# Two-layer trunk: HGRN and S5, then attention, each with routed experts

A Trainium2 kernel in Tile, and a series of changes to it. Each change is traced through the code, then its result is given.

Layer 0 mixes HGRN and S5 branches and layer 1 runs attention; each layer ends in a router, sixteen expert tiles and up to `NOV` overflow tiles. Weights stream by DMA into 8 KiB-per-partition units of tag `u` (`NUNIT = 13`) and `rx`, and `hilo` splits them into high and low parts that `mm3` multiplies in three TensorE products accumulating in PSUM. Expert outputs are scaled on ScalarE and added into the DRAM tensor `self.yd` by accumulating indirect DMAs, which `scattered` chains four turns apart. Overflow tiles run under `tc.If(nov > o)`, each block prefetching weights and inputs for the next through `state`. Semaphores come from tracked tile accesses, apart from the edges that `after` adds and `declare_no_dep` drops by hand; a closing normalisation uses VectorE Newton steps.

## The inputs

The reference program's inputs, by name, type and shape:

~~~text
x: float32 [1, 512, 1024]
hgrn_lb_logits: float32 [3, 512]
ev_w_in: float32 [1, 1024, 2560]
ev_a_norm: float32 [1, 512]
ev_s5_a_re: float32 [1, 32, 64]
ev_s5_a_im: float32 [1, 32, 64]
ev_s5_log_dt: float32 [1, 32]
ev_s5_b_re: float32 [1, 32, 64, 16]
ev_s5_b_im: float32 [1, 32, 64, 16]
ev_s5_c_re: float32 [1, 32, 16, 64]
ev_s5_c_im: float32 [1, 32, 16, 64]
ev_s5_d: float32 [1, 512]
ev_s5_w_glu: float32 [1, 512, 1024]
ev_w_out: float32 [1, 1024, 1024]
od_w_in: float32 [1, 1024, 1536]
od_sinks: float32 [1, 8]
od_w_out: float32 [1, 1024, 1024]
ln1_g: float32 [2, 1024]
ln1_b: float32 [2, 1024]
moe_w_group: float32 [2, 1024, 4]
moe_b_group: float32 [2, 4]
moe_w_expert: float32 [2, 1024, 16]
moe_b_expert: float32 [2, 16]
moe_w_gate_up: float32 [2, 16, 1024, 512]
moe_w_down: float32 [2, 16, 256, 1024]
ln2_g: float32 [2, 1024]
ln2_b: float32 [2, 1024]
~~~

## The kernel

This version passes the check below. Parts that the changes do not touch are left out, as marked.

~~~python
from contextlib import ExitStack
from itertools import islice
import concourse.bass as bass
import concourse.tile as tile
from concourse import mybir
from concourse.masks import make_identity
F32 = mybir.dt.float32
F32R = mybir.dt.float32r
BF = mybir.dt.bfloat16
I32 = mybir.dt.int32
U8 = mybir.dt.uint8
AF = mybir.ActivationFunctionType
ALU = mybir.AluOpType
AX = mybir.AxisListType
PSUM = bass.MemoryType.PSUM
DRAM = bass.MemoryType.DRAM
MUL, ADD, SUB = ALU.mult, ALU.add, ALU.subtract
L = 512
D = 1024
KD = D // 128
NT = L // 128
ALPHA = 4.0 ** 0.25
NEXP = 16
NOV = 7
NTILE = NEXP + NOV
ORD = [4 * (i % 4) + i // 4 for i in range(NEXP)]
TURN = [ORD.index(e) for e in range(NEXP)] + list(range(NEXP, NTILE))
NUNIT = 13
AHEAD = 6
HGY = 7
PSP = ()
YB = 1, 2, 2, 5, 0
NTMP = 64
NPREP = 8
NTAB = 6
NFIRST = 4
SPT = 1
PRE = 3
NSP = 2
EARLY = 6
OUTP = False
XQ, HQ = 2, 0
QCS = 0, 1
QD0, QD1, WO0, WO1 = 3, 1.2, 44, 1.6
RINT = 12582912.0
ALL = slice(None)
def blk(i, n=128):
    return slice(i * n, (i + 1) * n)
def weave(main, *sides):
    wait = [0] * len(sides)
    done = [False] * len(sides)
    def poke(i):
        while wait[i] <= 0 and not done[i]:
            try:
                wait[i] = next(sides[i])
            except StopIteration:
                done[i] = True
# ... lines 58 to 64 left out
def run_all(gen):
    for _ in gen:
        pass
class Ops:
    def __init__(self, alloc):
        self.alloc, self.ops = alloc, []
    def __call__(self, fn, *ins, out=None):
        self.ops.append([fn, ins, out, None])
        return len(self.ops) - 1
# ... lines 74 to 95 left out
class Stream:
    def __init__(self, T):
        self.T, self.units, self.hl = T, [], {}
        self.nl = self.ns = self.inx = 0
        self.raw = {}
        self.ahead_split, self.ahead_load, self.limit = 3, 2, None
        self.pool = lambda c: False
    def add(self, load, extra=False):
        self.units.append((load, extra))
        return 2 * (len(self.units) - 1)
    def load_upto(self, u, extra=True):
        lim = len(self.units) if self.limit is None else self.limit
        while self.nl < min(u + 1, lim):
            load, can = self.units[self.nl]
            T = self.T
            ex = extra and can and T.rx is not None and self.inx < 4
            t = T.rx.tile([128, 2048], F32, name="rx") if ex else T.unit(F32)
            self.inx += ex
            load(t)
            self.raw[self.nl] = t, ex
            self.nl += 1
    def split_upto(self, c):
# ... lines 118 to 128 left out
    def get(self, c, ahead=None):
        self.split_upto(c + (self.ahead_split if ahead is None else ahead))
        t = self.hl.pop(c)
        return t[:, 0], t[:, 1]
class Trunk:
    def __init__(self, tc, ctx, ins, out, dbg=None):
        self.tc, self.nc, self.I, self.out, self.dbg = tc, tc.nc, ins, out, dbg or {}
        pool = lambda name, **k: ctx.enter_context(tc.tile_pool(name=name, **k))
# ... lines 137 to 141 left out
        self.st = Stream(self)
    def dump(self, name, ap):
        if name in self.dbg:
            self.nc.gpsimd.dma_start(self.dbg[name], ap)
    def acc(self):
        return self.ps.tile([128, 512], F32, name="acc", bufs=4)
    def sd(self):
        return self.ps.tile([128, 512], F32, name="sd", bufs=2)
    def tp(self):
        return self.ps.tile([128, 512], F32, name="tp", bufs=2)
    def unit(self, dt):
        return self.up.tile([128, 2048], dt, name="u")
    def unit4(self, dt=F32R):
        return self.unit(dt).rearrange("p (k t) -> p k t", k=4)
    def hilo(self, src, hi, lo, pool=False):
        self.nc.scalar.copy(hi, src)
        (self.nc.gpsimd if pool else self.nc.vector).tensor_sub(lo, src, hi)
    def mm3(self, ps, ah, al, bh, bl, start, stop):
        nc = self.nc
        nc.tensor.matmul(ps, ah, bh, start=start, stop=False)
        nc.tensor.matmul(ps, ah, bl, start=False, stop=False)
        nc.tensor.matmul(ps, al, bh, start=False, stop=stop)
    def transpose4(self, src, h, step=False):
        tp = self.tp()
        for j in range(4):
            s = slice(512 * h + j, 512 * h + 512, 4) if step else blk(4 * h + j)
            self.nc.tensor.transpose(tp[:, blk(j)], src[:, s], self.idf)
        return tp.rearrange("p (j t) -> p j t", j=4)
    def consts(self):
        nc, c = self.nc, self.cst
        self.idf = c.tile([128, 128], F32, name="idf")
        make_identity(nc, self.idf)
        self.eps_ln = c.tile([128, 1], F32, name="epsln")
        nc.vector.memset(self.eps_ln, 1e-5)
        self.eps_rms = c.tile([128, 1], F32, name="epsrms")
        nc.vector.memset(self.eps_rms, 1e-6)
        self.x1d = self.dr.tile([L, D], F32, name="x1d")
        self.x2d = self.dr.tile([L, D], F32, name="x2d")
        self.yd = self.dr.tile([L, D], F32, name="yd")
    def consts2(self):
        nc, c = self.nc, self.cst
        self.lt = c.tile([128, 128], BF, name="lt")
        self.iof = c.tile([128, 128], F32, name="iof")
        f = c.tile([128, 128], F32, name="ltf")
# ... lines 186 to 189 left out
        self.onesf = c.tile([128, 128], F32, name="onesf")
        nc.gpsimd.memset(self.onesf, 1.0)
        self.ones = c.tile([128, 128], BF, name="ones")
# ... lines 193 to 195 left out
        iop = c.tile([128, 1], F32, name="iop")
        nc.gpsimd.iota(iop, pattern=[[0, 1]], base=0, channel_multiplier=1,
                       allow_small_or_imprecise_dtypes=True)
        bid = c.tile([128, 4], F32, name="bid")
        nc.gpsimd.iota(bid, pattern=[[128, 4]], base=-8192, channel_multiplier=0,
                       allow_small_or_imprecise_dtypes=True)
        self.b128 = c.tile([128, 4], F32, name="b128")
        nc.gpsimd.tensor_scalar(self.b128, bid, 8192.0, None, op0=ADD)
        self.Q = c.tile([128, 8, 5], BF, name="Q")
        nc.gpsimd.tensor_copy(self.Q[:, :, 0], iop.to_broadcast([128, 8]))
        nc.gpsimd.tensor_copy(self.Q[:, :, 1].rearrange("p (a k) -> p a k", k=2), bid.unsqueeze(2).to_broadcast([128, 4, 2]))
        self.io16 = c.tile([128, 4, 4], F32, name="io16")
        nc.gpsimd.tensor_copy(self.io16, self.iof[:, 0:4].unsqueeze(1).to_broadcast([128, 4, 4]))
        self.rm8 = c.tile([128, 16, 8], F32, name="rm8")
        nc.gpsimd.memset(self.rm8, 1.0)
        nc.gpsimd.memset(self.rm8[:, :, 0:1], 0.0)
        self.one16 = c.tile([128, 16], F32, name="one16")
        nc.gpsimd.memset(self.one16, 1.0)
    def lnparams(self, g, b, q):
        nc = self.nc
        gt = self.mo.tile([128, D], F32, name="lng", bufs=1)
        bt = self.mo.tile([128, D], F32, name="lnb", bufs=1)
# ... lines 218 to 220 left out
    def rsqrt_steps(self, z, var, n, pool, eps=1e-5, of=1):
        V = self.nc.vector
        t = lambda nm, dt=F32: pool.tile([128, n], dt, name="rq" + nm, bufs=4)
        h, m, y = t("h"), t("m"), t("i", I32)
        if of == 1:
            V.tensor_scalar(h, var, eps, 0.5, op0=ADD, op1=MUL)
        else:
            V.tensor_scalar(h, var, 0.5 / of, 0.5 * eps, op0=MUL, op1=ADD)
        yield 1
        V.tensor_scalar(y, h.bitcast(I32), -0.5, float(0x5f3759df - 0x400000 - 0x80000000), op0=MUL, op1=ADD)
        y = y.bitcast(F32)
        for i in range(3):
            yield 1
            if n == 1 and self.fuse:
                V.scalar_tensor_tensor(m, y, h, y, op0=MUL, op1=MUL)
            else:
                V.tensor_mul(m, y, y)
                yield 1
                V.tensor_mul(m, m, h)
            yield 1
            V.scalar_tensor_tensor(z, m, -1.5, y, op0=ADD, op1=MUL)
            y = z
    def rsqrt(self, var, n, pool, eps=1e-5):
        z = pool.tile([128, n], F32, name="rqy", bufs=4)
        run_all(self.rsqrt_steps(z, var, n, pool, eps))
        return z
    def ln_stats(self, st, r, h):
        self.nc.vector.bn_stats(st[:, h, :], r[:, blk(h, 512)])
    def ln_center(self, r, mean):
        self.nc.vector.scalar_tensor_tensor(r, r, mean, self.lnp[0], op0=SUB, op1=MUL)
# ... lines 251 to 253 left out
        def rows4(w, r0, c0, n=4, cols=512):
            def f(t):
                self.wq.dma_start(t.rearrange("p (k f) -> p k f", k=n),
                             w[r0:r0 + n * 128, c0:c0 + cols].rearrange("(k p) f -> p k f", p=128))
            return f
        c = self.c = {}
        def group(name, w, c0):
            c[name] = st.add(rows4(w, 0, c0))
            st.add(rows4(w, 512, c0))
# ... lines 263 to 278 left out
            def rows(w, r0, n):
                def f(t):
                    self.wq.dma_start(t.rearrange("p (k f) -> p k f", k=n),
                                      w[r0:r0 + n * 128, :].rearrange("(p k) f -> p k f", k=n))
                st.add(f, extra=True)
# ... lines 284 to 294 left out
            def f(t):
                v = t.rearrange("p (k m f) -> p k m f", k=4, m=2)
                for m in range(2):
                    sp.dma_start(v[:, :, m, :], I["od_w_in"][0][u * 512:(u + 1) * 512, 768 * m + 512:768 * m + 768]
                                 .rearrange("(k p) f -> p k f", p=128))
# ... lines 300 to 306 left out
            def f(t):
                v = t.rearrange("p (k f) -> p k f", k=4)
                for b in range(2):
                    r0 = m * 512 + b * 256
                    sp.dma_start(v[b * 64:(b + 1) * 64], I["od_w_out"][0][r0:r0 + 256, blk(h, 512)].rearrange("(i p) f -> p i f", p=64))
# ... lines 312 to 316 left out
    def xk(self, k, s):
        return self.xh[k // 4][:, k % 4, s], self.xl[k // 4][:, k % 4, s]
    def chunk(self, c, ahead=None):
        hi, lo = self.st.get(c, ahead)
        f = lambda t: t.rearrange("p (k f) -> p k f", k=2)
        return f(hi), f(lo)
# ... lines 323 to 346 left out
    def new_xT(self):
        self.xh = [self.unit4() for _ in range(2)]
        self.xl = [self.unit4() for _ in range(2)]
    def put_xT(self, src, tt):
        for h in range(2):
            self.hilo(self.transpose4(src, h), self.xh[h][:, :, blk(tt)], self.xl[h][:, :, blk(tt)])
    def even(self, x):
        nc, tc, I = self.nc, self.tc, self.I
        with ExitStack() as es:
            pj = es.enter_context(tc.tile_pool(name="pj", bufs=1))
            e5 = es.enter_context(ExitStack())
            self.s5 = e5.enter_context(tc.tile_pool(name="s5", bufs=1))
            self.new_xT()
# ... lines 360 to 371 left out
            V = pj.tile([128, NT, 512], F32, name="V")
            U = pj.tile([128, 16, 4, 2, 16], F32, name="U")
            F = pj.tile([128, 4, 512], F32, name="F")
            Q = pj.tile([128, 4, 512], F32, name="Q")
            G = pj.tile([128, NT, 512], F32, name="G")
# ... lines 377 to 386 left out
            def values():
                ac = [self.acc() for _ in range(4)]
                def mm(j, W, k):
                    ah, al = self.xk(k, blk(j))
                    self.mm3(ac[j], ah, al, W[0][:, k % 2], W[1][:, k % 2], k == 0, k == 7)
                self.put_xT(rows[0], 0)
                W = [self.chunk(c["v"] + i, 1 - i) for i in range(2)]
# ... lines 394 to 400 left out
                for i in range(2, 4):
                    W = self.chunk(c["v"] + i)
# ... lines 403 to 415 left out
            def put_u(j, a):
                nc.scalar.copy(U[:, :, j].rearrange("c r g n -> c g r n"),
                               a.rearrange("c (g r n) -> c g r n", g=2, n=16))
# ... lines 419 to 429 left out
            def side():
                yield from self.s5_batches(U, tabs)
                yield from self.glu_prep(U)
            weave(main(), side())
            e5.close()
            self.hg = es.enter_context(tc.tile_pool(name="hg", bufs=1))
# ... lines 436 to 440 left out
    def hgrn_bounds(self, pj):
        nc, s5 = self.nc, self.s5
        V, lg = nc.vector, self.lbl
        mx = s5.tile([128, 4], F32, name="lbm")
# ... lines 445 to 451 left out
        lb = self.lb = s5.tile([128, 4], F32, name="lb")
        V.tensor_mul(lb, lg[:, 0, :], mx)
        om = self.om = s5.tile([128, 4], F32, name="lbo")
        V.tensor_scalar(om, lb, -1.0, 1.0, op0=MUL, op1=ADD)
        self.dec = pj.tile([128, 4, 8], F32, name="dec")
    def hgrn_f(self, F, Q, pj):
        nc, V = self.nc, self.nc.vector
        A, B = [self.unit(F32).rearrange("p (h t) -> p h t", h=4) for _ in range(2)]
# ... lines 460 to 480 left out
    def hgrn_main(self, V, G):
        nc, hg, I = self.nc, self.hg, self.I
        ng = hg.tile([128, 512], F32, name="ng")
        nc.gpsimd.dma_start(ng, I["ev_a_norm"].to_broadcast([128, 512]))
        cmf = hg.tile([128, 128], F32, name="cmf")
# ... lines 486 to 489 left out
        cm = hg.tile([128, 4, 128], U8, name="cm")
        nc.gpsimd.tensor_copy(cm, cmf.unsqueeze(1).to_broadcast([128, 4, 128]))
        atm, ktz = [], []
        for i in range(2):
            a = hg.tile([128, 4, 128], F32, name=f"atm{i}")
            nc.gpsimd.memset(a, 0.0)
            atm.append(a)
            k = hg.tile([128, 2, 4, 128], F32, name=f"ktz{i}")
            nc.gpsimd.memset(k, 0.0)
            ktz.append(k)
        zb = hg.tile([1, 512], BF, name="zb")
        nc.gpsimd.memset(zb, 0.0)
        S = []
        for h in range(4):
            z = hg.tile([128, 128], F32, name=f"S{h}", bufs=3)
            nc.gpsimd.memset(z, 0.0)
            S.append(z)
        ms = self.ms = hg.tile([128, NT, 4], F32, name="ms")
# ... lines 508 to 521 left out
        for tt in range(NT):
            k, a = ktz[tt % 2], atm[tt % 2]
            prev = []
            for hh in range(2):
# ... lines 526 to 530 left out
                for c in range(2):
                    for h in (2 * hh, 2 * hh + 1):
# ... lines 533 to 536 left out
                        ns = hg.tile([128, 128], F32, name=f"S{h}", bufs=3)
# ... lines 538 to 543 left out
            po = self.sd()
            nc.tensor.matmul(po, zb[:, 0:128], zb, start=True, stop=False)
            for h in range(4):
                nc.tensor.matmul(po[:, blk(h)], a[:, h, :], V[:, tt, blk(h)], start=False, stop=False)
            for c in range(2):
                for h in range(4):
                    t = tt * 128 + c * 64
                    nc.tensor.matmul(po[blk(c, 64), blk(h)], self.QD[:, h, t:t + 64], prev[h][c],
                                     start=False, stop=h == 3)
            nc.scalar.copy(V[:, tt, :], po)
            sq = hg.tile([128, 512], F32, name="sq", bufs=2)
            nc.scalar.activation(sq, po, AF.Square)
            nc.vector.reduce_sum(ms[:, tt, :], sq.rearrange("p (h v) -> p h v", h=4), axis=AX.X)
            nc.vector.tensor_mul(G[:, tt, :], G[:, tt, :], ng)
            yield 1
    def hgrn_out_prep(self, O):
        nc, hg = self.nc, self.hg
        msf = self.ms.rearrange("p a b -> p (a b)")
        nc.vector.tensor_scalar(msf, msf, 1.0 / 128, None, op0=MUL)
        self.rsm = self.rsqrt(msf, 16, hg, 1e-6).rearrange("p (a b) -> p a b", a=NT)
        self.yh, self.yl = self.unit4(), self.unit4()
# ... lines 565 to 578 left out
    def s5_first(self):
        nc, s5, I = self.nc, self.s5, self.I
        self.a16 = []
        for nm in ("re", "im"):
            t = s5.tile([16, 2, 64], F32, name="a" + nm)
            nc.sync.dma_start(t, I["ev_s5_a_" + nm][0].rearrange("(g r) p -> r g p", g=2))
            self.a16.append(t)
        self.ld = s5.tile([16, 2], F32, name="ld")
        nc.sync.dma_start(self.ld, I["ev_s5_log_dt"][0].rearrange("(g r) -> r g", g=2))
    def s5_loads(self):
# ... lines 589 to 591 left out
        for nm in ("re", "im"):
            t = s5.tile([128, 16, 16], F32, name="b" + nm)
# ... lines 594 to 597 left out
        for nm in ("re", "im"):
            cn = s5.tile([128, 2, 2, 64], F32, name="cn" + nm)
# ... lines 600 to 602 left out
        self.lgt = s5.tile([12, 128], F32, name="lblg")
        q.dma_start(self.lgt, I["hgrn_lb_logits"].rearrange("r (h k) -> (r h) k", h=4))
        self.dsk = s5.tile([128, 512], F32, name="dsk")
        q.dma_start(self.dsk, I["ev_s5_d"].to_broadcast([128, 512]))
    def s5_clear(self):
        G, s5 = self.nc.gpsimd, self.s5
        self.EPs = [[s5.tile([128, 4, 5, 2, 16], F32, name=f"EP{j}{i}") for i in range(2)] for j in range(2)]
        self.VT = [s5.tile([128, 4, 4, 2, 16], F32, name=f"VT{i}") for i in range(2)]
        self.MM = s5.tile([128, 4, 4, 32], F32, name="MM")
        self.R4 = s5.tile([128, 4, 128], F32, name="R4")
        self.H = [s5.tile([128, 4, 128], F32, name=f"H{i}") for i in range(2)]
        self.BB = [s5.tile([128, 16, 2, 16], F32, name=f"BB{i}") for i in range(2)]
# ... lines 615 to 618 left out
    def s5_consts(self):
        G, s5 = self.nc.gpsimd, self.s5
        self.dp = s5.tile([128, 16, 2, 16], F32, name="dp")
        G.tensor_copy(self.dp.rearrange("c r g n -> c g r n"), self.dsk.rearrange("c (g r n) -> c g r n", g=2, n=16))
        self.rm = s5.tile([128, 512], F32, name="dsk")
        G.memset(self.rm, 1.0)
        G.memset(self.rm.rearrange("p (c t) -> p c t", t=64)[:, :, 0:1], 0.0)
    def s5_transposes(self):
# ... lines 627 to 629 left out
        self.lbl = s5.tile([128, 3, 4], F32, name="lbl")
        nc.scalar.copy(self.lbl, tp[:, 64:76].rearrange("p (r h) -> p r h", r=3))
        self.C = []
        for i in range(2):
# ... lines 634 to 636 left out
            c = s5.tile([128, 16, 16], F32, name=f"c{i}")
            nc.scalar.copy(c, tp[:, :256].rearrange("p (r n) -> p r n", n=16))
            self.C.append(c)
    def s5_prep(self):
        nc, s5, I = self.nc, self.s5, self.I
        V = nc.vector
        lb16 = s5.tile([16, 2, 64], F32, name="dtb")
# ... lines 644 to 647 left out
        par = s5.tile([128, 3, 16], F32, name="par")
# ... lines 649 to 651 left out
        def kept():
            n[0] += 1
            return s5.tile([128, 16], F32, name=f"p{n[0]}")
        ops = Ops(lambda: s5.tile([128, 16], F32, name="ptmp", bufs=NTMP))
        def tt(a, b, op, out=None):
            return ops(lambda o, a, b: V.tensor_tensor(o, a, b, op=op), a, b, out=out)
        def ts(a, s1, s2=None, op0=MUL, op1=ADD, out=None):
            if s2 is None:
                return ops(lambda o, a: V.tensor_scalar(o, a, s1, None, op0=op0), a, out=out)
            return ops(lambda o, a: V.tensor_scalar(o, a, s1, s2, op0=op0, op1=op1), a, out=out)
        def stt(a, s, b, op0, op1, out=None):
            return ops(lambda o, a, b: V.scalar_tensor_tensor(o, a, s, b, op0=op0, op1=op1), a, b, out=out)
        def rint(a, scale, off=0.0):
            if off:
                a, scale = ts(a, scale, off), 1.0
            return ts(ts(a, scale, RINT), -RINT, None, op0=ADD)
# ... lines 668 to 703 left out
        def cmul(a, b, o=(None, None)):
            return (tt(tt(a[0], b[0], MUL), tt(a[1], b[1], MUL), SUB, o[0]),
                    tt(tt(a[0], b[1], MUL), tt(a[1], b[0], MUL), ADD, o[1]))
        def square(a, o=(None, None)):
            x, y, xy = tt(a[0], a[0], MUL), tt(a[1], a[1], MUL), tt(a[0], a[1], MUL)
            f = ts(tt(x, y, ADD), -1.0, 2.0)
            return tt(tt(x, y, SUB), f, MUL, o[0]), stt(xy, 2.0, f, MUL, MUL, o[1])
        self.pw = [s5.tile([128, 16, 4], F32, name=f"pw{i}") for i in range(2)]
# ... lines 712 to 732 left out
    def s5_inner(self):
# ... lines 734 to 736 left out
        tmp = s5.tile([128, 16, 16], F32, name="btmp")
        for nm, x, y, op in (("re", self.fr, self.fi, SUB), ("im", self.fi, self.fr, ADD)):
            o = s5.tile([128, 16, 16], F32, name="cn" + nm)
# ... lines 740 to 746 left out
    def s5_tables(self):
# ... lines 748 to 751 left out
        x1, x2 = [s5.tile([128, 16, 32], F32, name=n) for n in ("g1", "g2")]
# ... lines 753 to 767 left out
    def s5_powers(self, x, q, k0, n, nm):
# ... lines 769 to 772 left out
        t = [s5.tile([128, 4, 4, 16], F32, name=i)[:, :, :n] for i in ("btmp", "bre", "bim", "pt")]
# ... lines 774 to 777 left out
    def s5_inputs(self, q):
        G = self.nc.gpsimd
# ... lines 780 to 786 left out
    def s5_outputs(self, q):
        G, EP = self.nc.gpsimd, self.EPs[q % 2]
# ... lines 789 to 796 left out
    def s5_batches(self, U, tabs):
        nc, s5, I = self.nc, self.s5, self.I
        Vv = nc.vector
        big = lambda nm: s5.tile([128, 4, 128], F32, name=nm)
        Y = U.rearrange("c r j g n -> c r j (g n)")
        f2 = lambda a: a.rearrange("p r c -> p (r c)")
        for q in range(4):
# ... lines 804 to 861 left out
            for r in range(4):
                o = yp[:, blk(r)]
                nc.tensor.matmul(o, ut[:, r, :], self.MM[:, r].rearrange("p l f -> p (l f)"), start=True, stop=False)
                for i in range(2):
                    nc.tensor.matmul(o, self.H[i][:, r, :], EP[i][:, r, 1:5].rearrange("p k g n -> p (k g n)"),
                                     start=False, stop=i == 1)
            Vv.tensor_add(Y[:, ps], Y[:, ps], yp.rearrange("c (r l f) -> c r l f", r=4, l=4))
            yield YB[4] if q < 3 else 3
        self.Y = Y
    def glu_prep(self, U):
        nc = self.nc
        Y = self.Y
# ... lines 874 to 886 left out
    def glu(self):
        nc = self.nc
        W = [self.st.get(self.c["glu"] + k, 3 - k) for k in range(4)]
        self.zh, self.zl = self.unit4(), self.unit4()
        for fb in range(4):
# ... lines 892 to 901 left out
            sg = self.hg.tile([128, 512], F32, name="sg", bufs=2)
            nc.scalar.activation(sg, z[1], AF.Sigmoid)
            zz = self.hg.tile([128, 512], F32, name="zz", bufs=2)
            nc.vector.tensor_mul(zz, z[0], sg)
            self.hilo(zz, self.zh[:, fb, :], self.zl[:, fb, :])
    def wo_start(self, layer):
        self.wacc = [self.acc() for _ in range(NT)]
    def mixk(self, layer, i):
        first = layer == 0
        h, l = (self.zh, self.zl) if (i < 4) == first else (self.yh, self.yl)
        return h[:, i % 4, :], l[:, i % 4, :]
# ... lines 913 to 921 left out
    def wo_finish(self, layer, x):
        nc, mo, I = self.nc, self.mo, self.I
        V = nc.vector
        res, mv, sts, rs = [], [], [], []
        for tt in range(NT):
            r = mo.tile([128, D], F32, name="row", bufs=self.nrow)
# ... lines 928 to 930 left out
        wg, we = [mo.tile([128, KD, n], F32, name="wr" + str(n), bufs=1) for n in (4, 16)]
# ... lines 932 to 936 left out
        bg = mo.tile([128, 2, KD], F32, name="bg", bufs=1)
# ... lines 938 to 940 left out
        bb = mo.tile([128, 20], F32, name="bb", bufs=1)
# ... lines 942 to 945 left out
        wb = mo.tile([128, KD, 2, 20], F32, name="wb", bufs=1)
# ... lines 947 to 949 left out
        gs = mo.tile([128, 20], F32, name="gs", bufs=1)
# ... lines 951 to 957 left out
        W = [self.chunk(self.c[f"wo{layer}1"] + c, 3 - c) for c in range(4)]
        for tt in range(NT):
            sts.append(mo.tile([128, 2, 6], F32, name="bnst", bufs=4))
            mv.append(mo.tile([128, 2], F32, name="bnmv", bufs=4))
            if layer == 0:
                resid(tt, 0, self.wacc[tt])
        lg = mo.tile([128, NT, 20], F32, name="lg", bufs=1)
# ... lines 965 to 985 left out
        def trans(tt, h):
            tp = self.tp()
            for j in range(4):
                nc.tensor.transpose(tp[:, blk(j)], res[tt][:, 512 * h + j:512 * h + 512:4], self.idf)
            nc.scalar.copy(xt1[tt // 2][:, tt % 2, 4 * h:4 * h + 4], tp.rearrange("p (j t) -> p j t", j=4))
# ... lines 991 to 996 left out
        def base(tt):
            nc.scalar.mul(res[tt], res[tt], ALPHA)
            nc.scalar.dma_start(self.yd[blk(tt), :], res[tt])
        def logits(tt, h):
            for k in range(4 * h, 4 * h + 4):
                nc.tensor.matmul(lpv[tt], xt1[tt // 2][:, tt % 2, k], wb[:, k, 1, :], start=k == 0, stop=k == KD - 1)
        def logits_end(tt):
            V.scalar_tensor_tensor(lg[:, tt, :], gs, mv[tt][:, 0:1], lpv[tt], op0=MUL, op1=ADD)
            V.scalar_tensor_tensor(lg[:, tt, :], lg[:, tt, :], rs[tt], bb, op0=MUL, op1=ADD)
        def shared():
            for k in range(KD):
                nc.tensor.matmul(lp[:, 80:120], self.onesf, wb[:, k].rearrange("p a e -> p (a e)"), start=k == 0, stop=k == KD - 1)
            V.tensor_add(bb, bb, lp[:, 80:100])
            V.tensor_scalar(gs, lp[:, 100:120], -1.0, None, op0=MUL)
        def pre():
            st.load_upto(first // 2 + 4 + PRE, False)
        at = {}
        ev = lambda step, f, *a: at.setdefault(step, []).append((f, a))
# ... lines 1015 to 1037 left out
        logits_end(3)
        st.pool, st.ahead_load = lambda i: False, 0
        self.dump(f"lg{layer}", lg)
        return lg, lambda: store(3), lambda: [base(tt) for tt in (1, 2, 3)]
    def odd(self):
        nc, tc, I, c = self.nc, self.tc, self.I, self.c
        with ExitStack() as es:
            at = self.at = es.enter_context(tc.tile_pool(name="at", bufs=1))
            idb = at.tile([128, 128], BF, name="idb")
            nc.vector.tensor_copy(idb, self.idf)
            mf = at.tile([128, 256], F32, name="mf")
# ... lines 1049 to 1053 left out
            mk = at.tile([128, 256], BF, name="mk")
            nc.gpsimd.tensor_copy(mk, mf)
            sk = at.tile([128, 8], F32, name="sk")
            nc.gpsimd.dma_start(sk, I["od_sinks"].to_broadcast([128, 8]))
            self.idb, self.mk, self.sk = idb, mk, sk
            self.QS = at.tile([128, 16, 512], F32R, name="QS")
            self.KH = at.tile([128, 2, 2, 512], F32R, name="KH")
            self.KL = at.tile([128, 2, 2, 512], F32R, name="KL")
            self.VH = at.tile([128, NT, 2, 128], F32R, name="VH")
            self.VL = at.tile([128, NT, 2, 128], F32R, name="VL")
# ... lines 1064 to 1076 left out
    def attention_side(self, put):
        c, st = self.c, self.st
        now = [0]
        def at(t):
            d = max(0, int(t) - now[0])
            now[0] += d
            return d
        n = 0
        W = []
        st.pool, st.ahead_load = lambda i: True, 2
        for j in range(4):
            a = self.acc()
            for i in range(8):
                if i % 2 == 0 and j == 0:
                    W.append(self.chunk(c["qd"] + i // 2, min(1, 3 - i // 2)))
                bh, bl = self.xk(i, ALL)
# ... lines 1093 to 1109 left out
        for h in range(2):
            W = [self.chunk(c["wo10"] + 2 * h + i, 1 - i) for i in range(2)]
# ... lines 1112 to 1127 left out
    def odd_load(self):
        st, c = self.st, self.c
        st.ahead_split, st.ahead_load, st.limit = 4, 2, c["moe1"] // 2
        st.pool = lambda c: False
        st.load_upto(c["kv"] // 2 + 1)
    def odd_start(self):
        st, c = self.st, self.c
        self.W = [self.chunk(c["kv"] + i, 3 - i) for i in range(4)]
        st.load_upto(c["qc"] // 2 + 1)
        self.new_xT()
        self.vacc = [self.acc()[:, 0:256].rearrange("p (m f) -> p m f", m=2) for _ in range(NT)]
    def kvw(self, k, m, s):
        return [t.rearrange("p k (m f) -> p k m f", m=2)[:, k % 2, m, s] for t in self.W[k // 2]]
    def odd_token(self, tt, r):
        self.nc.sync.dma_start(self.x2d[blk(tt), :], r)
        self.put_xT(r, tt)
        for k in range(KD):
            ah, al = self.xk(k, blk(tt))
            self.mm3(self.vacc[tt], ah, al, *self.kvw(k, ALL, slice(128, 256)), k == 0, k == 7)
# ... lines 1147 to 1188 left out
    def att_scores(self, job, d):
# ... lines 1190 to 1192 left out
        W = (tt + 1 - k0) * 128
        mask = self.mk[:, 256 - W:256] if m == 0 else self.mk[:, 128:256]
        mw = mask.shape[-1]
        st = at.tile([128, 6, 2], F32, name="st", bufs=4)
        one = W <= 256
        bank = None
        S = []
        for x in range(2):
# ... lines 1201 to 1204 left out
            ks = slice(k0 * 128, (tt + 1) * 128)
            nc.tensor.matmul(o, q, self.KH[:, m, g, ks], start=True, stop=False)
            nc.tensor.matmul(o, q, self.KL[:, m, g, ks], start=False, stop=False)
            nc.tensor.matmul(o[:, W - mw:W], self.idb, mask, start=False, stop=True)
            S.append(o)
        if one:
            nc.vector.reduce_max(st[:, 0, :], bank[:, :2 * W].rearrange("p (i k) -> p i k", i=2), axis=AX.X)
        else:
            for x in range(2):
                nc.vector.reduce_max(st[:, 0, x:x + 1], S[x], axis=AX.X)
        d.update(S=S, st=st, W=W, k0=k0)
    def att_shift(self, job, d):
# ... lines 1217 to 1225 left out
    def att_exp(self, job, d):
        nc, st, W = self.nc, d["st"], d["W"]
        P = d["P"] = self.at.tile([128, 2, 512], F32, name="P", bufs=5)
# ... lines 1229 to 1233 left out
    def att_sum(self, job, d):
        nc, st = self.nc, d["st"]
        if job[0] == 0:
            nc.vector.tensor_add(st[:, 4, :], st[:, 4, :], st[:, 2, :])
        nc.vector.reciprocal(st[:, 5, :], st[:, 4, :])
    def att_norm(self, job, d):
        nc, st, W, P = self.nc, d["st"], d["W"], d["P"]
        nc.vector.tensor_scalar(P[:, 0, :W], P[:, 0, :W], st[:, 5, 0:1], None, op0=MUL)
        nc.gpsimd.tensor_scalar(P[:, 1, :W], P[:, 1, :W], st[:, 5, 1:2], None, op0=MUL)
    def att_transpose(self, job, d):
        nc, P, nk = self.nc, d["P"], d["W"] // 128
        d["pt"] = []
        for b0 in range(0, nk, 2):
# ... lines 1247 to 1251 left out
            pt = self.at.tile([128, 2, 512], F32R, name="pt", bufs=4)
# ... lines 1253 to 1268 left out
    def router(self, layer, lg, between):
        nc, mo = self.nc, self.mo
        V = nc.vector
        n = [0]
        def t(shape, dt=F32):
            n[0] += 1
            return mo.tile([128] + shape, dt, name=f"r{n[0]}", bufs=1)
        Q = self.Q
# ... lines 1277 to 1281 left out
        M, S = t([4, NT, 4]), t([4, NT])
        gm, gi, ge, eg = t([NT]), t([NT]), t([NT, 4]), t([NT, 4])
        e1, e2, ex = t([NT, 4, 4]), t([NT, 4, 4]), t([NT, 4, 4])
        V.tensor_reduce(M[:, 0], el, axis=AX.X, op=ALU.max)
        V.tensor_reduce(gm, gl, axis=AX.X, op=ALU.max)
        V.tensor_tensor(e1, el, b16(M[:, 0]), op=ALU.is_lt)
        V.tensor_tensor(eg, gl, b4(gm), op=ALU.is_lt)
        V.scalar_tensor_tensor(e1, e1, 100.0, io16, op0=MUL, op1=ADD)
        V.scalar_tensor_tensor(eg, eg, 100.0, io4, op0=MUL, op1=ADD)
        V.tensor_reduce(M[:, 2], e1, axis=AX.X, op=ALU.min)
        V.tensor_reduce(gi, eg, axis=AX.X, op=ALU.min)
        V.tensor_tensor(e1, e1, b16(M[:, 2]), op=ALU.is_equal)
        V.tensor_tensor(eg, eg, b4(gi), op=ALU.is_equal)
        V.scalar_tensor_tensor(e2, e1, -1e30, el, op0=MUL, op1=ADD)
        V.tensor_sub(ge, gl, b4(gm))
        nc.scalar.activation(ge, ge, AF.Exp)
        V.tensor_reduce(M[:, 1], e2, axis=AX.X, op=ALU.max)
        V.tensor_tensor(ex, e2, b16(M[:, 1]), op=ALU.is_lt)
        V.scalar_tensor_tensor(ex, ex, 100.0, io16, op0=MUL, op1=ADD)
        V.tensor_reduce(M[:, 3], ex, axis=AX.X, op=ALU.min)
        V.tensor_mul(M, M, eg.unsqueeze(1).to_broadcast([128, 4, NT, 4]))
        V.reduce_sum(S, M, axis=AX.X)
        eid = t([NT, 2])
        V.scalar_tensor_tensor(eid, gi.unsqueeze(2).to_broadcast([128, NT, 2]), 4.0,
# ... lines 1306 to 1315 left out
        pp = self.sd()
        nc.tensor.matmul(pp[:, 0:128], self.lt, f2(E), start=True, stop=False)
        V.tensor_tensor_scan(f2(inc), f2(self.rm8), f2(E), 0.0, op0=MUL, op1=ADD)
        V.tensor_tensor(P, inc, E, op=SUB)
        nc.tensor.matmul(pp[:, 0:128], self.ones, f2(P), start=False, stop=True)
        tot = t([16], BF)
        V.tensor_copy(tot, inc[:, :, 7])
        tab = self.sd()
        nc.tensor.matmul(tab[:, 256:272], self.ones, tot, start=True, stop=True)
        between()
        self.toki, self.oint, self.gate = t([NTILE], I32), t([8], I32), t([NTILE])
        RR = t([8 * 5 * NTILE], BF)
        R1 = RR[:, 0:16 * NEXP].rearrange("p (q a s) -> p q a s", q=8, a=2)
# ... lines 1329 to 1331 left out
        V.tensor_mul(pe, pp[:, 0:128].rearrange("p (e q) -> p e q", q=8), E)
        V.reduce_sum(pos, pe.rearrange("p e q -> p q e"), axis=AX.X)
        OH = t([8, 128], BF)
        hot = lambda q, by: V.tensor_tensor(OH[:, q], self.iof.unsqueeze(1).to_broadcast([128, 4, 128]),
# ... lines 1336 to 1341 left out
        V.tensor_copy(tb0[:, 0:16], tab[:, 0:16])
        V.scalar_tensor_tensor(self.toki[:, 0:16], tb0[:, 0:16], 8192.0, tab[:, 16:32], op0=ADD, op1=ADD)
        yield 1
        cnt, ov, io, bo = t([16]), t([16]), t([16]), t([16])
# ... lines 1346 to 1354 left out
        gp = t([NT])
        V.reduce_sum(gp, ge, axis=AX.X)
        V.tensor_sub(bo, io, ov)
        V.reciprocal(gp, gp)
# ... lines 1359 to 1361 left out
        be, z, tl = t([8]), t([8]), t([8])
        V.reduce_sum(be, pe.rearrange("p e q -> p q e"), axis=AX.X)
        V.reciprocal(w, w)
        V.scalar_tensor_tensor(z, be, 15.0, eidq, op0=ADD, op1=SUB)
# ... lines 1366 to 1374 left out
        OT, R = t([8, NTILE], BF), RR.rearrange("p (q a s) -> p q a s", q=8, a=5)
# ... lines 1376 to 1385 left out
        for q in range(8):
            nc.tensor.matmul(tab2[:, 0:5 * NTILE], OH[:, q, :], R[:, q].rearrange("p a s -> p (a s)"), start=q == 0, stop=q == 7)
        oe, oi = t([NOV, 16]), t([8])
        V.tensor_tensor(oe, io.unsqueeze(1).to_broadcast([128, NOV, 16]),
                        self.iof[:, 0:NOV].unsqueeze(2).to_broadcast([128, NOV, 16]), op=ALU.is_le)
        V.reduce_sum(oi[:, 0:NOV], oe, axis=AX.X)
        V.tensor_copy(self.oint[:, 7:8], io[:, 15:16])
        V.tensor_scalar(self.oint[:, 0:NOV], oi[:, 0:NOV], 15.0, None, op0=ALU.min)
        tb = t([4, NTILE])
        tabv = tab2[:, 0:5 * NTILE].rearrange("p (a s) -> p a s", a=5)
        V.tensor_copy(tb, tabv[:, 1:5])
        V.tensor_add(self.gate, tb[:, 1], tb[:, 2])
        V.tensor_add(self.gate, self.gate, tb[:, 3])
        V.scalar_tensor_tensor(self.toki[:, 16:NTILE], tb[:, 0, 16:NTILE], 8192.0, tabv[:, 0, 16:NTILE], op0=ADD, op1=ADD)
    def gather(self, s):
        nc = self.nc
        xg = self.xg[TURN[s] % len(self.xg)]
        nc.gpsimd.indirect_dma_start(out=xg, out_offset=None, in_=self.x1d,
                                     in_offset=bass.IndirectOffsetOnAxis(ap=self.toki[:, s:s + 1], axis=0),
                                     bounds_check=L - 1, oob_is_err=False)
    def xgT(self, s):
        xt = self.unit(F32R).rearrange("p (s k t) -> p s k t", s=2, k=8)
# ... lines 1408 to 1411 left out
    def gate_up(self, hp, xt, c, hi, lo):
        for kk in range(2):
            k = 2 * c + kk
            self.mm3(hp, xt[:, 0, k], xt[:, 1, k], hi[:, kk], lo[:, kk], k == 0, k == 7)
    def hidden(self, s, hp):
        nc, mo = self.nc, self.mo
        sl = mo.tile([128, 256], F32, name="sl")
        nc.scalar.activation(sl, hp[:, 0:256], AF.Silu)
        hh = mo.tile([128, 256], F32, name="hh")
        nc.vector.tensor_mul(hh, hp[:, 256:512], sl)
        return hh
    def hiddenT(self, hh):
# ... lines 1424 to 1426 left out
        ht = self.mo.tile([128, 2, 256], F32R, name="ht")
        self.hilo(tp[:, :256], ht[:, 0], ht[:, 1])
        return ht
    def scatter(self, s, ys):
        return self.scattered(s, self.nc.gpsimd.indirect_dma_start(out=self.yd, out_offset=bass.IndirectOffsetOnAxis(ap=self.toki[:, s:s + 1], axis=0),
                                                                   in_=ys, in_offset=None, bounds_check=L - 1, oob_is_err=False, compute_op=ADD))
    def down(self, s, ht, W, ys=None):
        nc, mo = self.nc, self.mo
        ys = mo.tile([128, D], F32, name="row", bufs=self.nrow) if ys is None else ys
        yp = [self.acc() for _ in range(2)]
        for k in range(2):
            hi, lo = W(k)
            for c in range(2):
                cs = blk(c, 512)
                self.mm3(yp[c], ht[:, 0, blk(k)], ht[:, 1, blk(k)], hi[:, cs], lo[:, cs], k == 0, k == 1)
        for c in range(2):
            nc.scalar.activation(ys[:, blk(c, 512)], yp[c], AF.Copy, scale=self.gate[:, s:s + 1])
        return lambda: self.scatter(s, ys)
    def after(self, inst, *before):
        for b in before:
            self.tc.add_manual_dep(inst.ins, b.ins.name, mybir.DependencyInfo(mybir.DependencyClass.Sync, mybir.DependencyReason.DATA))
    def scattered(self, s, inst):
        i = TURN[s]
        if i < NEXP:
            for j, b in enumerate(self.sc):
                if (i - j) % 4:
                    self.tc.declare_no_dep(inst.ins, b.ins, reason="rows of two groups")
            self.after(inst, *self.sc[i - 4:i - 3])
            self.sc.append(inst)
        else:
            self.after(inst, *self.sc[-4:])
    def moe(self, layer, lg, between, start, before, after, finish):
# ... lines 1459 to 1470 left out
        self.wq = nc.scalar
        st.load_upto(c // 2 + 4 + EARLY, False)
        self.wq = nc.sync
        st.ahead_load = AHEAD
        st.split_upto(c + 4)
        next(router)
        def products(s, qs, xt):
# ... lines 1478 to 1480 left out
            for q in qs:
                self.gate_up(hp, xt, q, *self.chunk(c))
                c += 1
        stay = layer == 1
        if stay:
            ylast = mo.tile([128, D], F32, name="ylast", bufs=1)
            tok, t4 = [mo.tile([128, n], F32, name=f"ltok{n}", bufs=1) for n in (1, NT)]
# ... lines 1488 to 1493 left out
        for e in range(NEXP):
# ... lines 1495 to 1497 left out
            if e:
                scatter()
            if more:
                xt = xn
# ... lines 1502 to 1511 left out
            if e == 0:
                start()
            if e == 1 and stay:
                nc.gpsimd.memset(ylast, 0.0)
                nc.gpsimd.memset(tok, -1.0)
            if e == 2:
                self.lnparams(I["ln2_g"][layer], I["ln2_b"][layer], nc.gpsimd)
            if e == 3:
                nov = nc.values_load(self.oint[0:1, 7:8], min_val=0, max_val=NOV)
                oex = [nc.values_load(self.oint[0:1, o:o + 1], engines=[mybir.EngineType.SP], min_val=0, max_val=NEXP - 1)
                       for o in range(NOV)]
            scatter = self.down(ORD[e], ht, lambda k: st.get(c + k))
            c += 2
        scatter()
        gu, dn = I["moe_w_gate_up"][layer], I["moe_w_down"][layer]
        def load(o, u):
            r = self.rx.tile([128, 2048], F32, name="rx") if u < 2 else self.unit(F32)
            ex = bass.ds(oex[o], 1)
            if u < 2:
                nc.sync.dma_start(r.rearrange("p (k f) -> p k f", k=4),
                                  gu[ex, blk(u, 512), :].rearrange("o (p k) f -> p (o k) f", k=4))
            else:
                nc.sync.dma_start(r.rearrange("p (k f) -> p k f", k=2), dn[ex].rearrange("o (p k) f -> p (o k) f", k=2))
            return r
        def part(r, i, pool=False):
            t = self.unit(F32R).rearrange("p (s f) -> p s f", s=2)
            self.hilo(r[:, blk(i % 2, 1024)], t[:, 0], t[:, 1], pool)
            return t
        first = [load(0, u) for u in range(3)]
        before()
        def overflow(o, r0, W, xt):
            s = NEXP + o
            if o and stay:
                self.scatter(s - 1, ylast)
            if o == 0:
                r0, r1, r2 = first
                W = [part(r0, i) for i in range(2)]
                xt = self.xgT(s)
            else:
                r1, r2 = load(o, 1), load(o, 2)
            if o + 1 < NOV:
                r0 = load(o + 1, 0)
            W += [part(r1, 2), part(r1, 3), part(r2, 4), part(r2, 5)]
            hp = self.acc()
            for i in range(4):
                self.gate_up(hp, xt, i, *[W[i][:, j].rearrange("p (k f) -> p k f", k=2) for j in range(2)])
            hh = self.hidden(s, hp)
            if o + 1 < NOV:
                xt = self.xgT(s + 1)
            if o + 2 < NOV:
                self.gather(s + 2)
            ht = self.hiddenT(hh)
            Wd = W[4:]
            if o + 1 < NOV:
                W = [part(r0, i) for i in range(2)]
            scatter = self.down(s, ht, lambda k: (Wd[k][:, 0], Wd[k][:, 1]), ylast if stay else None)
            if stay:
                nc.gpsimd.tensor_copy(tok, self.toki[:, s:s + 1])
            else:
                scatter()
            return r0, W, xt
        state = None, None, None
        for o in range(NOV):
            with tc.If(nov > o):
                state = overflow(o, *state)
        rows = []
        mv = mo.tile([128, NT, 2], F32, name="bnmv4", bufs=1)
        for tt in range(NT):
            r = mo.tile([128, D], F32, name="row", bufs=self.nrow)
            self.after(nc.sync.dma_start(r, self.yd[blk(tt), :]), *self.sc[-4:])
            rows.append(r)
        after()
        V = nc.vector
        g, b = self.lnp
        t = lambda nm: mo.tile([128, NT], F32, name=nm, bufs=1)
        rs, sm, ss = t("lnrs"), t("lnsm"), t("lnss")
        nm = t("lnnm")
        def stats(tt):
            s = mo.tile([128, 2, 6], F32, name="bnst", bufs=4)
# ... lines 1591 to 1594 left out
        def sums(tt):
            nc.scalar.activation(self.xg[tt - 2], rows[tt], AF.Identity, accum_out=sm[:, tt:tt + 1])
        def means():
            V.tensor_scalar(nm[:, 2:4], sm[:, 2:4], -1.0 / D, None, op0=MUL)
        def squares(tt):
            nc.scalar.activation(self.xg[tt - 2], rows[tt], AF.Square, bias=nm[:, tt:tt + 1], accum_out=ss[:, tt:tt + 1])
# ... lines 1601 to 1606 left out
        def norm(tt):
            r = rows[tt]
            m, op = (mv[:, tt, 0:1], SUB) if tt < 2 else (nm[:, tt:tt + 1], ADD)
            V.scalar_tensor_tensor(r, r, m, g, op0=op, op1=MUL)
            V.scalar_tensor_tensor(r, r, rs[:, tt:tt + 1], b, op0=MUL, op1=ADD)
# ... lines 1612 to 1629 left out
        else:
# ... lines 1631 to 1635 left out
            for c in range(2):
                self.hilo(ylast[:, blk(c, 512)], y[:, 0, blk(c, 512)], y[:, 1, blk(c, 512)])
            S = [[f() for _ in range(2)] for f in (self.sd, self.tp, self.acc, self.acc)]
            sh = mo.tile([128, NT, 2], F32, name="lnsh", bufs=1)
            def own(tt):
                for c in range(2):
                    nc.tensor.matmul(S[tt][c], self.idf, rows[tt][:, blk(c, 512)], start=True, stop=False)
            def add(tt):
                for c in range(2):
                    for i in range(2):
                        nc.tensor.matmul(S[tt][c], oh[:, tt, :], y[:, i, blk(c, 512)], start=False, stop=i == 1)
            def first_pass(tt, c):
                V.scalar_tensor_tensor(rows[tt][:, blk(c, 512)], S[tt][c], mv[:, tt, 0:1], g[:, blk(c, 512)], op0=SUB, op1=MUL)
            def second_pass(tt):
                V.scalar_tensor_tensor(rows[tt], rows[tt], rs[:, tt:tt + 1], b, op0=MUL, op1=ADD)
                finish(tt, rows[tt])
            def bn(tt):
                s = mo.tile([128, 2, 6], F32, name="bnst", bufs=4)
                for h in range(2):
                    V.bn_stats(s[:, h, :], S[tt][h])
                V.bn_aggr(mv[:, tt, :], s)
            def passes(tt, z):
# ... lines 1658 to 1662 left out
                run_all(z)
            self.fuse = True
            for tt in range(NT):
                own(tt)
# ... lines 1667 to 1683 left out
    def run(self):
# ... lines 1685 to 1689 left out
        for layer in range(2):
# ... lines 1691 to 1695 left out
            with ExitStack() as em:
                self.mo = em.enter_context(tc.tile_pool(name="mo", bufs=2))
                self.rx = em.enter_context(tc.tile_pool(name="rxp", bufs=4))
                self.fuse = False
                self.xg = []
                self.nrow = 6 - layer
                for i in range(4):
                    self.xg.append(self.mo.tile([128, D], F32, name=f"xg{i}", bufs=1))
# ... lines 1704 to 1711 left out
def trunk_kernel(tc, ins, out, dbg=None):
    with ExitStack() as ctx:
        ctx.enter_context(tc.manual_schedule())
        Trunk(tc, ctx, ins, out, dbg).run()
_INS = ['x', 'hgrn_lb_logits', 'ev_w_in', 'ev_a_norm', 'ev_s5_a_re', 'ev_s5_a_im', 'ev_s5_log_dt',
# ... lines 1717 to 1719 left out
_OUTS = [((1, 512, 1024), 'float32')]
def kernel(**inputs):
    import numpy as _np
    import concourse.bacc as _bacc
    import concourse.tile as _tile
    from concourse import mybir as _mybir
    from concourse.bass_utils import run_bass_kernel_spmd as _run
    nc = _bacc.Bacc("TRN2", target_bir_lowering=False, num_devices=1)
    arrays, args = {}, {}
    for name in _INS:
        a = _np.ascontiguousarray(inputs[name])
        arrays[f"in_{name}_dram"] = a
        args[name] = nc.dram_tensor(f"in_{name}_dram", a.shape, _mybir.dt.from_np(a.dtype), kind="ExternalInput").ap()
    shape, dtype = _OUTS[0]
    out = nc.dram_tensor("out_0_dram", shape, _mybir.dt.from_np(_np.dtype(dtype)), kind="ExternalOutput").ap()
    with _tile.TileContext(nc) as tc:
        trunk_kernel(tc, args, out)
    r = _run(nc, [arrays], core_ids=[0])
    return r.results[0]["out_0_dram"]
~~~

## The check

Each version is built for the chip and then run in the instruction-level simulator with its race detector on. The run must end, and the outputs must be finite and agree with the reference within bounds. A version can fail by a data race (a PSUM bank conflict among them), a semaphore race, a deadlock, NaN or inf, wrong values, a read of memory that it has not written, or a refusal by the build. The simulator fills memory that was never written with NaN and refuses most reads of bytes that still belong to an earlier tile. Tile gives a tile its slot at its first write; tiles of one tag take their slots in the order in which the code first writes them, while other ready work may be reordered; a deadlock over slots is found when the kernel is built.

## Change 1, to the kernel above

~~~diff
--- before.py
+++ after.py
@@ -1571,9 +1571,13 @@
                 scatter()
             return r0, W, xt
         state = None, None, None
-        for o in range(NOV):
-            with tc.If(nov > o):
-                state = overflow(o, *state)
+        with tc.If(nov > 0):
+            state = overflow(0, *state)
+        with tc.If(nov > 1):
+            state = overflow(1, *state)
+            for o in range(2, NOV):
+                with tc.If(nov > o):
+                    state = overflow(o, *state)
         rows = []
         mv = mo.tile([128, NT, 2], F32, name="bnmv4", bufs=1)
         for tt in range(NT):
~~~

The change takes the overflow loop apart: `overflow(0)` keeps its own `tc.If`, while the blocks for overflow tiles 2 to `NOV - 1` move, one after another, inside the `tc.If(nov > 1)` that holds `overflow(1)`. Two things are to be checked: whether `r0`, `W` and `xt` still hold their slots when the next block reads them, and whether semaphore counts agree on taken and skipped paths at both nesting levels.

`overflow(0)` returns two `part` results in `W` and one `xgT(s + 1)` result in `xt`. All three come from `unit`, tag `u`, which has `NUNIT = 13` slots. Their readers are the `gate_up` matmuls of `overflow(1)`, so the three slots stay held until the `nov > 1` block has run. The returned `r0` has already been split and is not read again. The data therefore survives. One value, `nov`, decides both levels, and the generated waits cover either path, so the second place holds too.

What decides is the size of the body. A conditional block is scheduled as one unit and starts only when as many slots of a tag are free as its body still needs. `overflow(1)` writes 8 tiles of `u`: `load(o, 2)`, four parts, `xgT(s + 1)` and two parts. Tiles 2 to 5 now add 8 each and tile 6 adds 5, giving 45, which occupy all 13 slots.

Three slots are held by `xt` and `W`, leaving no more than 10. Those three are read by matmuls inside the block itself. What the block waits for is the two slots of the `kv` units that `odd_load` loads before it and `odd_start` reads after it: deadlock at build.

Verdict: it deadlocks.

Result: the version deadlocked.

~~~text
DeadlockException: Deadlock detected!
Tile u_4689 (needed by I-4686, BassTileConditionalBlock from kernel.py::1576) is waiting for a slot of tag 'u' (without tag= or offset=, a tile's tag is its name) of pool 'up' (bufs=13); only 5 of that tag's slots are held (by u_4565, u_4568, u_4636, u_4660, u_4663), but this control-flow block can't start until as many are free as its body uses.
If the tiles on a line above must be live at the same time, raise bufs= for their tag or give some of them another tag.
  line 1739, in kernel: with _tile.TileContext(nc) as tc:
~~~

## Change 2, to the kernel above

~~~diff
--- before.py
+++ after.py
@@ -231,12 +231,9 @@
         y = y.bitcast(F32)
         for i in range(3):
             yield 1
-            if n == 1 and self.fuse:
-                V.scalar_tensor_tensor(m, y, h, y, op0=MUL, op1=MUL)
-            else:
-                V.tensor_mul(m, y, y)
-                yield 1
-                V.tensor_mul(m, m, h)
+            V.tensor_mul(m, y, y)
+            yield 1
+            V.tensor_mul(m, m, h)
             yield 1
             V.scalar_tensor_tensor(z, m, -1.5, y, op0=ADD, op1=MUL)
             y = z
~~~

The change removes the branch of `rsqrt_steps` that forms `m` in one `scalar_tensor_tensor`, so every call uses two `tensor_mul` instructions with a `yield` between them. Two things are to be checked: whether every consumer of the generator, `passes` included, exhausts it before `rs` is read, and whether the in-place write of `m` is ordered between the square of `y` and the update of `z`.

`self.fuse = False` is set for each layer in `run`, and `self.fuse = True` only in the closing part of `moe`. Calls before that already take the two-`tensor_mul` arm. For the remaining calls with `n == 1` the generator grows from 7 yields to 10. `run_all` is `for _ in gen`, so it depends on no count; `rsqrt` drives the steps through it, and `passes` has `run_all(z)` as its last statement. On return every step, including the last write of `z`, has been issued, so a `second_pass` traced after it finds `rs[:, tt:tt + 1]` complete.

`V.tensor_mul(m, y, y)` writes `m`, `V.tensor_mul(m, m, h)` reads and rewrites it element by element, and the update of `z` reads `m` and `y`. All are VectorE instructions. The Trainium skill's VectorE page says that the drain does not make a same-engine read-after-write safe; here each tile access is tracked and given its wait. `h`, `m` and `y` belong to one generator, so interleaving at the new `yield` touches none of them. (y·y)·h replaces (y·h)·y, a rounding difference only.

Verdict: it passes the check.

Result: the version passed the check.

## Change 3, to the kernel above

~~~diff
--- before.py
+++ after.py
@@ -1570,9 +1570,10 @@
             else:
                 scatter()
             return r0, W, xt
-        state = None, None, None
-        for o in range(NOV):
-            with tc.If(nov > o):
+        with ExitStack() as ex:
+            state = None, None, None
+            for o in range(NOV):
+                ex.enter_context(tc.If(nov > o))
                 state = overflow(o, *state)
         rows = []
         mv = mo.tile([128, NT, 2], F32, name="bnmv4", bufs=1)
~~~

The change enters each overflow `tc.If(nov > o)` on one `ExitStack`, so every block lies inside the one before and all close together after the loop. Two things are to be checked: whether the `u` and `rx` slots that each `overflow` call takes can be released inside blocks that are still open, and whether the reads of `self.yd` into `rows` wait for the scatters on every path.

`first = [load(0, u) for u in range(3)]` runs before any block: units 0 and 1 take `rx` slots and unit 2 takes a `u` slot. Only `part(r2, 4)` and `part(r2, 5)` in `overflow(0)` read that last tile. `overflow(0)` writes 10 tiles of `u`, tiles 1 to 5 write 8 each and tile 6 writes 5. The stack closes after the loop, so all 55 lie in the body of `tc.If(nov > 0)`.

A conditional block is one unit and starts only when as many slots of a tag are free as its body still needs. Fifty-five tiles occupy all 13 slots of `NUNIT`, and `r2` holds one, leaving no more than 12. `r2` is read inside the block, but the two `kv` units that `odd_load` loads before it hold two more slots until `odd_start`, after it: a deadlock at build.

The `rows` reads of `self.yd` are traced after the stack closes, behind every scatter, so that order was kept.

Verdict: it deadlocks.

Result: the version deadlocked.

~~~text
DeadlockException: Deadlock detected!
Tile u_4572 (needed by I-4571, BassTileConditionalBlock from kernel.py::1573) is waiting for a slot of tag 'u' (without tag= or offset=, a tile's tag is its name) of pool 'up' (bufs=13); only 3 of that tag's slots are held (by u_4563, u_4565, u_4568), but this control-flow block can't start until as many are free as its body uses.
If the tiles on a line above must be live at the same time, raise bufs= for their tag or give some of them another tag.
  line 1736, in kernel: with _tile.TileContext(nc) as tc:
~~~
